# A change to a kernel

A Trainium2 kernel in Tile. Each change is traced through the code before it is run; then its result is given, and at the end why.

## The inputs

From the reference program:

~~~python
D_MODEL = 2048
BATCH = 1
SEQ = 128
DEPTH = 2
DEC_BATCH = 1
DEC_SEQ = 256
PAST_LEN = 128
GRID_W = 64
HEAD_DIM = 128
ROPE_QUARTER = HEAD_DIM // 4
ROPE_THETA = 10000.0
NORM_EPS = 1e-6
Q_BLOCK = 128
A_HEADS = 8
A_DK = 128
A_DV = 128
A_CHUNK = 32
A_W = A_HEADS * A_DV
B_HEADS = 8
B_KV_HEADS = 2
B_GROUP = B_HEADS // B_KV_HEADS
B_W = B_HEADS * HEAD_DIM
C_HEADS = 16
C_KV_HEADS = 4
C_GROUP = C_HEADS // C_KV_HEADS
C_W = C_HEADS * HEAD_DIM
WINDOW = 128
L0_SIZES = (A_HEADS * A_DK, A_HEADS * A_DK, A_HEADS * A_DK, A_W, A_W,
            B_W, B_KV_HEADS * HEAD_DIM, B_KV_HEADS * HEAD_DIM, B_W)
L0_IN = 3 * A_HEADS * A_DK + 2 * A_W + 2 * B_W + 2 * B_KV_HEADS * HEAD_DIM
L1_SIZES = (C_W, C_KV_HEADS * HEAD_DIM, C_KV_HEADS * HEAD_DIM, C_W)
L1_IN = 2 * C_W + 2 * C_KV_HEADS * HEAD_DIM
kernel_name = "hybrid_hgrn2_axialgqa_swa_prefix_dit_step"
_drawn_inputs = setup_inputs
def setup_inputs(seed: int = 0) -> dict:
    key = jax.random.key(seed)
    ks = jax.random.split(key, 32)
    D = D_MODEL
    def nrm(k, shape, s):
        return jax.random.normal(k, shape, jnp.float32) * s
    return {
        "x_prompt": nrm(ks[0], (BATCH, SEQ, D), 1.0),
        "x_sample": nrm(ks[1], (DEC_BATCH, DEC_SEQ, D), 1.0),
        "state_l0_hgrn": nrm(ks[2], (DEC_BATCH, 2, A_HEADS, A_DK, A_DV), 0.5),
        "cache_l0_k": nrm(ks[3], (DEC_BATCH, PAST_LEN, B_KV_HEADS, HEAD_DIM), 1.0),
        "cache_l0_v": nrm(ks[4], (DEC_BATCH, PAST_LEN, B_KV_HEADS, HEAD_DIM), 1.0),
        "cache_l1_k": nrm(ks[5], (DEC_BATCH, PAST_LEN, C_KV_HEADS, HEAD_DIM), 1.0),
        "cache_l1_v": nrm(ks[6], (DEC_BATCH, PAST_LEN, C_KV_HEADS, HEAD_DIM), 1.0),
        "c": nrm(ks[7], (DEC_BATCH, D), 1.0),
        "c_ctx": nrm(ks[8], (D,), 1.0),
        "lb_gamma": nrm(ks[9], (DEPTH + 1, 2, A_HEADS * A_DK), 0.1),
        "l0_norm": 1.0 + nrm(ks[10], (D,), 0.1),
        "l0_w_mod": nrm(ks[11], (D, 3 * D), D ** -0.5),
        "l0_b_mod": nrm(ks[12], (3 * D,), 0.02),
        "l0_w_in": nrm(ks[13], (D, L0_IN), D ** -0.5),
        "l0_w_out": nrm(ks[14], (A_W + B_W, D), (A_W + B_W) ** -0.5),
        "l0_a_onorm": 1.0 + nrm(ks[15], (A_DV,), 0.1),
        "l0_b_qnorm": 1.0 + nrm(ks[16], (HEAD_DIM,), 0.1),
        "l0_b_knorm": 1.0 + nrm(ks[17], (HEAD_DIM,), 0.1),
        "l1_norm": 1.0 + nrm(ks[18], (D,), 0.1),
        "l1_w_mod": nrm(ks[19], (D, 3 * D), D ** -0.5),
        "l1_b_mod": nrm(ks[20], (3 * D,), 0.02),
        "l1_w_in": nrm(ks[21], (D, L1_IN), D ** -0.5),
        "l1_w_out": nrm(ks[22], (C_W, D), C_W ** -0.5),
        "l1_c_qnorm": 1.0 + nrm(ks[23], (HEAD_DIM,), 0.1),
        "l1_c_knorm": 1.0 + nrm(ks[24], (HEAD_DIM,), 0.1),
        "l1_c_sink": nrm(ks[25], (C_HEADS,), 0.5),
    }
def setup_inputs(seed=0):
    import zlib
    import numpy as np
    out = dict(_drawn_inputs(seed))
    spreads = {}
    factors = {'state_l0_hgrn': 22.838,
     'cache_l0_k': 3.755,
     'cache_l0_v': 3.163,
     'l0_b_qnorm': 8.0,
     'l1_c_qnorm': 8.0,
     'l1_c_sink': 8.0}
    for name, (base, spread) in spreads.items():
        noise = np.random.default_rng([zlib.crc32(name.encode()), seed]).standard_normal(out[name].shape)
        drawn = base * np.exp(spread * noise) if base else spread * noise
        out[name] = jnp.asarray(drawn.astype(out[name].dtype))
    for name, factor in factors.items():
        out[name] = (out[name] * factor).astype(out[name].dtype)
    return out
~~~

## The kernel

This version passes the check below.

~~~python
from contextlib import ExitStack
import concourse.bass as bass
import concourse.tile as tile
from concourse import mybir
from concourse._compat import with_exitstack
F32 = mybir.dt.float32
F32R = mybir.dt.float32r
U8 = mybir.dt.uint8
AF = mybir.ActivationFunctionType
ALU = mybir.AluOpType
AX = mybir.AxisListType
P = 128
D = 2048
KT = D // P
T = 384
EPS = 1e-6
NEG = -1e30
BOOST = 100000
LATER = 200
RATE = 0.8
C_ID, C_ONE, C_SCAN, C_SEL, C_ALL = 0, 128, 256, 640, 642
C_NEG, C_COS, C_SIN, C_ALL2 = 0, 128, 384, 640
@with_exitstack
def trunk_kernel(ctx: ExitStack, tc: tile.TileContext, I, O):
    nc = tc.nc
    PSUM = bass.MemoryType.PSUM
    cpool = ctx.enter_context(tc.tile_pool(name="cpool", bufs=1))
    wpool = ctx.enter_context(tc.tile_pool(name="wpool", bufs=1))
    hpool = ctx.enter_context(tc.tile_pool(name="hpool", bufs=1))
    tpool = ctx.enter_context(tc.tile_pool(name="tpool", bufs=1))
    mpool = ctx.enter_context(tc.tile_pool(name="mpool", bufs=1))
    psm = ctx.enter_context(tc.tile_pool(name="psm", bufs=4, space=PSUM))
    psx = ctx.enter_context(tc.tile_pool(name="psx", bufs=4, space=PSUM))
    uid = [0]
    def nm(s):
        uid[0] += 1
        return f"{s}_{uid[0]}"
    def px():
        return psx.tile([P, 512], F32, tag="px", name=nm("px"))
    def t6(tag, dt=F32):
        return tpool.tile([P, 1536], dt, tag=f"t{tag}", name=nm(f"t{tag}"))
    def small(n, tag="sm", bufs=4):
        return mpool.tile([P, n], F32, tag=f"{tag}{n}", name=nm(tag), bufs=bufs)
    ct = cpool.tile([P, C_ALL], F32, name="ct")
    nc.sync.dma_start(ct, I["consts"])
    mk = cpool.tile([P, 4 * P], U8, name="mk")
    mkf = t6("K")[:, 0:4 * P]
    nc.scalar.dma_start(mkf, I["masks"])
    nc.vector.tensor_copy(mk, mkf)
    ident = ct[:, C_ID:C_ID + P]
    ones = ct[:, C_ONE:C_ONE + P]
    one1 = ct[:, C_ONE:C_ONE + 1]
    scanm = ct[:, C_SCAN:C_SCAN + T]
    sel = ct[:, C_SEL:C_SEL + 2]
    m_ge, m_le, m_gt, m_lt = (mk[:, i * P:(i + 1) * P] for i in range(4))
    nhalf = cpool.tile([P, 48], F32, name="nhalf")
    nc.vector.memset(nhalf, -0.5)
    def load_x(tag, g, eng):
        t = t6(tag).rearrange("p (b c) -> p b c", b=3)
        cs = slice(g * 512, (g + 1) * 512)
        eng.dma_start(t[:, 0, :], I["x_prompt"][0, :, cs])
        eng.dma_start(t[:, 1:3, :], I["x_sample"][0, :, cs].rearrange("(b p) c -> p b c", p=P))
        return t
    xs = [load_x("ABCD"[g], g, nc.sync) for g in range(4)]
    rowa = mpool.tile([P, P], F32, tag="p512", bufs=2, name="rowa")
    rowb = mpool.tile([P, P], F32, tag="p512", bufs=2, name="rowb")
    nc.scalar.dma_start(rowb[0:16, :], I["c_ctx"].rearrange("(k p) -> k p", p=P))
    nc.scalar.dma_start(rowb[16:32, :], I["c"][0].rearrange("(k p) -> k p", p=P))
    nc.scalar.dma_start(rowb[32:80, :], I["lb_gamma"].rearrange("i d (h p) -> (i d h) p", p=P))
    for l in range(2):
        nc.scalar.dma_start(rowa[64 * l:64 * l + 16, :], I[f"l{l}_norm"].rearrange("(k p) -> k p", p=P))
        nc.scalar.dma_start(rowa[64 * l + 16:64 * l + 64, :], I[f"l{l}_b_mod"].rearrange("(k p) -> k p", p=P))
    pt = px()
    nc.tensor.transpose(pt[:, 0:80], rowb[0:80, :], ident[0:80, 0:80])
    nc.tensor.transpose(pt[:, 128:256], rowa, ident)
    par = cpool.tile([P, 256], F32, name="par")
    nc.vector.tensor_copy(par[:, 0:80], pt[:, 0:80])
    nc.vector.tensor_copy(par[:, 128:256], pt[:, 128:256])
    gcol = [par[:, 128 + 64 * l:128 + 64 * l + 16] for l in range(2)]
    bcol = [par[:, 128 + 64 * l + 16:128 + 64 * l + 64] for l in range(2)]
    cs32 = t6("L")[:, 0:KT * 32].rearrange("p (k c) -> p k c", k=KT)
    nc.vector.memset(cs32, 0.0)
    th = small(32)
    nc.scalar.activation(th, par[:, 0:32], AF.Tanh, scale=0.5)
    nc.vector.scalar_tensor_tensor(out=th, in0=th, scalar=1.0, in1=par[:, 0:32], op0=ALU.add, op1=ALU.mult)
    csil = cpool.tile([P, KT, 2], F32, name="csil")
    thv = th.rearrange("p (c k) -> p k c", c=2)
    nc.vector.tensor_scalar(out=csil, in0=thv, scalar1=0.5, scalar2=None, op0=ALU.mult)
    nc.vector.tensor_copy(cs32[:, :, 0:2], csil)
    lbg = par[:, 32:80].rearrange("p (i c) -> p i c", i=3)
    lbm = small(16)
    nc.vector.tensor_tensor(out=lbm, in0=lbg[:, 0], in1=lbg[:, 1], op=ALU.max)
    nc.vector.tensor_tensor(out=lbm, in0=lbm, in1=lbg[:, 2], op=ALU.max)
    lbe = mpool.tile([P, 3, 16], F32, tag="lbe", name="lbe")
    nc.vector.tensor_tensor(out=lbe, in0=lbg, in1=lbm.unsqueeze(1).broadcast_to([P, 3, 16]), op=ALU.subtract)
    nc.scalar.activation(lbe, lbe, AF.Exp)
    lbs = small(16)
    nc.vector.tensor_tensor(out=lbs, in0=lbe[:, 0], in1=lbe[:, 1], op=ALU.add)
    nc.vector.tensor_tensor(out=lbs, in0=lbs, in1=lbe[:, 2], op=ALU.add)
    lb = cpool.tile([P, 16], F32, name="lb")
    nc.vector.reciprocal(lbs, lbs)
    nc.vector.tensor_tensor(out=lb, in0=lbe[:, 0], in1=lbs, op=ALU.mult)
    onh = cpool.tile([P, P], F32, name="onh")
    nc.scalar.dma_start(onh, I["l0_a_onorm"].partition_broadcast(P))
    nc.vector.tensor_scalar(out=onh, in0=onh, scalar1=0.5, scalar2=None, op0=ALU.mult)
    nsink = cpool.tile([P, 16], F32, name="nsink")
    nc.scalar.dma_start(nsink, I["l1_c_sink"].partition_broadcast(P))
    sink = cpool.tile([P, 16], F32, name="sink")
    nc.vector.tensor_copy(sink, nsink)
    nc.vector.tensor_scalar(out=nsink, in0=nsink, scalar1=-1.0, scalar2=None, op0=ALU.mult)
    def swap(out, a, b):
        for i in range(2):
            nc.vector.tensor_tensor(out=out[..., i, :], in0=a[..., 1 - i, :], in1=b[..., i, :], op=ALU.mult)
    def quart(ap):
        return ap.rearrange("p (a two q) -> p a two q", two=2, q=32)
    def rope_tables(w):
        wb = apool.tile([P, P], F32, tag=f"wb_{w[-5:]}", name=nm("wb"))
        nc.scalar.dma_start(wb, I[w].partition_broadcast(P))
        cw = apool.tile([P, 2, P], F32, tag=f"cw_{w[-5:]}", name=nm("cw"))
        sw = apool.tile([P, 2, P], F32, tag=f"sw_{w[-5:]}", name=nm("sw"))
        for b in range(2):
            nc.vector.tensor_tensor(out=cw[:, b], in0=cosb[:, b], in1=wb, op=ALU.mult)
            swap(quart(sw[:, b]), quart(wb), quart(sinb[:, b]))
        return wb, cw, sw
    modc = [cpool.tile([P, 48, 2], F32, name=f"modc{l}") for l in range(2)]
    acol = [cpool.tile([P, KT, 2], F32, name=f"acol{l}") for l in range(2)]
    def w_view(w, k0, nk, c0, n=512):
        return w[k0 * P:(k0 + nk) * P, c0:c0 + n].rearrange("(k p) c -> p k c", p=P)
    def mod_cols(l, k0, nk, cp):
        nc.vector.tensor_tensor(
            out=modc[l][:, k0:k0 + nk, :], in0=cp.rearrange("p (k c) -> p k c", c=2),
            in1=bcol[l][:, k0:k0 + nk].unsqueeze(2).broadcast_to([P, nk, 2]), op=ALU.add)
        if KT <= k0 < 2 * KT:
            q = slice(k0 - KT, k0 - KT + nk)
            nc.vector.scalar_tensor_tensor(
                out=acol[l][:, q, :], in0=modc[l][:, k0:k0 + nk, :], scalar=1.0,
                in1=gcol[l][:, q].unsqueeze(2).broadcast_to([P, nk, 2]), op0=ALU.add, op1=ALU.mult)
    def mod_eighth(e):
        for part in range(2):
            ps = px()
            for k4 in range(4):
                raw = wpool.tile([P, 4, 256], F32, tag="raw", bufs=5, name=nm("mraw"))
                nc.sync.dma_start(raw, w_view(I["l0_w_mod"], 4 * k4, 4, part * D + e * 256, 256))
                for j in range(4):
                    nc.tensor.matmul(ps[32 * j:32 * j + 32, 0:256], lhsT=cs32[:, 4 * k4 + j, :], rhs=raw[:, j],
                                     start=(k4 == 0), stop=(k4 == 3))
                if k4 == 3:
                    ev = mpool.tile([P, 256], F32, tag="t2", bufs=2, name=nm("ev"))
                    nc.scalar.copy(ev, ps[:, 0:256])
                    cp = px()
                    for b in range(2):
                        nc.tensor.matmul(cp[:, 2 * b:2 * b + 2], lhsT=ev[:, b * P:b * P + P], rhs=sel, start=True, stop=True)
                    mod_cols(0, part * KT + 2 * e, 2, cp[:, 0:4])
                yield
    mod_state = {}
    def mod_dve(l, grp, k2):
        w = I[f"l{l}_w_mod"]
        raw = wpool.tile([P, 2, 512], F32, tag="mraw", bufs=2, name=nm("mraw"))
        nc.sync.dma_start(raw, w_view(w, 2 * k2, 2, grp * 512))
        if k2 == 0:
            mod_state["acc"] = mpool.tile([P, 2, 512], F32, tag="acc", name=nm("acc"))
        acc = mod_state["acc"]
        for j in range(2):
            for c in range(2):
                s = csil[:, 2 * k2 + j, c:c + 1]
                if k2 == 0 and j == 0:
                    nc.vector.tensor_scalar(out=acc[:, c], in0=raw[:, j], scalar1=s, scalar2=None, op0=ALU.mult)
                else:
                    nc.vector.scalar_tensor_tensor(out=acc[:, c], in0=raw[:, j], scalar=s, in1=acc[:, c],
                                                   op0=ALU.mult, op1=ALU.add)
        if k2 == 7:
            cp = px()
            for b in range(4):
                for c in range(2):
                    nc.tensor.matmul(cp[:, 2 * b + c:2 * b + c + 1], lhsT=acc[:, c, b * P:b * P + P], rhs=one1,
                                     start=True, stop=True)
            mod_cols(l, 4 * grp, 4, cp[:, 0:8])
    background = [(l, grp, k2) for l, gs in ((0, range(8, 12)), (1, range(0, 12))) for grp in gs for k2 in range(8)]
    pump_state = [0, 0.0]
    def pump(rate):
        pump_state[1] += RATE
        while pump_state[1] >= 1.0 and pump_state[0] < len(background):
            with tc.high_priority(-LATER):
                mod_dve(*background[pump_state[0]])
            pump_state[0] += 1
            pump_state[1] -= 1.0
    def w_pieces(w, c0, q):
        for k2 in range(2):
            kt = 4 * q + 2 * k2
            with tc.high_priority(BOOST):
                raw = wpool.tile([P, 2, 512], F32, tag="raw", bufs=5, name=nm("raw"))
                nc.sync.dma_start(raw, w_view(w, kt, 2, c0))
                hi = wpool.tile([P, 2, 512], F32R, tag="whi", bufs=2, name=nm("whi"))
                nc.scalar.copy(hi, raw)
                lo = wpool.tile([P, 2, 512], F32R, tag="wlo", bufs=2, name=nm("wlo"))
                nc.vector.tensor_tensor(out=lo, in0=raw, in1=hi.bitcast(F32), op=ALU.subtract)
            yield kt, hi, lo
    def group_a(w, c0, hq, rate=None):
        ps = [psm.tile([P, 512], F32, tag="mm", name=nm("mm")) for _ in range(4)]
        for q in range(4):
            hh, hl = hq[q]
            for kt, hi, lo in w_pieces(w, c0, q):
                for c in range(4):
                    for k in range(2):
                        kq = kt + k - 4 * q
                        first, last = kt + k == 0, kt + k == KT - 1
                        wh, wl = hi[:, k, c * P:c * P + P], lo[:, k, c * P:c * P + P]
                        nc.tensor.matmul(ps[c][:, 0:T], lhsT=wh, rhs=hh[:, kq], start=first, stop=False)
                        nc.tensor.matmul(ps[c][:, 0:T], lhsT=wh, rhs=hl[:, kq], start=False, stop=False)
                        nc.tensor.matmul(ps[c][:, 0:T], lhsT=wl, rhs=hh[:, kq], start=False, stop=last)
            for _ in range(2):
                pump(rate)
        return ps
    def group_b(w, c0, hq, rate=None):
        ps = [psm.tile([P, 512], F32, tag="mm", name=nm("mm")) for _ in range(3)]
        for q in range(4):
            hh, hl = hq[q]
            for kt, hi, lo in w_pieces(w, c0, q):
                for b in range(3):
                    for k in range(2):
                        kq = kt + k - 4 * q
                        first, last = kt + k == 0, kt + k == KT - 1
                        xh, xl = hh[:, kq, b * P:b * P + P], hl[:, kq, b * P:b * P + P]
                        nc.tensor.matmul(ps[b], lhsT=xh, rhs=hi[:, k], start=first, stop=False)
                        nc.tensor.matmul(ps[b], lhsT=xh, rhs=lo[:, k], start=False, stop=False)
                        nc.tensor.matmul(ps[b], lhsT=xl, rhs=hi[:, k], start=False, stop=last)
            for _ in range(2):
                pump(rate)
        return ps
    def hq_tiles(q):
        return [hpool.tile([P, 4, T], F32R, tag=f"h{s}{q}", name=nm(f"h{s}{q}")) for s in ("h", "l")]
    def sum_sq(ss, x, g):
        for b in range(3):
            junk = mpool.tile([P, 512], F32, tag="junk", name=nm("junk"))
            nc.scalar.activation(junk, x[:, b, :], AF.Square, accum_out=ss[:, b, g:g + 1])
    def turn_x(x, xt, copy):
        for k in range(4):
            ps = px()
            for b in range(3):
                nc.tensor.transpose(ps[:, b * P:b * P + P], x[:, b, k * P:k * P + P], ident)
            copy(xt[:, k, :], ps[:, 0:T])
    def rpow(out, ss, n, eps):
        nc.vector.tensor_scalar(out=out, in0=ss, scalar1=1.0 / n, scalar2=eps, op0=ALU.mult, op1=ALU.add)
        nc.gpsimd.tensor_tensor(out=out, in0=out, in1=nhalf[:, 0:out.shape[1]], op=ALU.pow)
    def rstd_row(ss):
        r = small(3)
        nc.vector.tensor_reduce(out=r, in_=ss, axis=AX.X, op=ALU.add)
        rpow(r, r, D, EPS)
        dg = mpool.tile([P, 3, P], F32, tag="junk", name=nm("dg"))
        for b in range(3):
            nc.vector.tensor_scalar(out=dg[:, b], in0=ident, scalar1=r[:, b:b + 1], scalar2=None, op0=ALU.mult)
        ps = px()
        nc.tensor.matmul(ps[:, 0:T], lhsT=ones, rhs=dg.rearrange("p b t -> p (b t)"), start=True, stop=True)
        rb = mpool.tile([P, T], F32, tag="rb", name=nm("rb"))
        nc.scalar.copy(rb, ps[:, 0:T])
        return rb
    CT = ((0, slice(0, P)), (1, slice(P, T)))
    def modulate(l, q, xt, rb, hq=None, ks=range(4)):
        hh, hl = hq_tiles(q) if hq is None else hq
        for k in ks:
            kt = 4 * q + k
            t = mpool.tile([P, T], F32, tag="ht", bufs=2, name=nm("ht"))
            for c, s in CT:
                a, b = acol[l][:, kt, c:c + 1], modc[l][:, kt, c:c + 1]
                nc.vector.scalar_tensor_tensor(out=t[:, s], in0=xt[:, k, s], scalar=a, in1=rb[:, s],
                                               op0=ALU.mult, op1=ALU.mult)
                nc.scalar.activation(hh[:, k, s], t[:, s], AF.Identity, bias=b)
                nc.vector.scalar_tensor_tensor(out=hl[:, k, s], in0=t[:, s], scalar=b,
                                               in1=hh[:, k, s].bitcast(F32), op0=ALU.add, op1=ALU.subtract)
        return hh, hl
    def split(dst, k, src):
        nc.scalar.copy(dst[0][:, k], src)
        nc.vector.tensor_tensor(out=dst[1][:, k], in0=src, in1=dst[0][:, k].bitcast(F32), op=ALU.subtract)
    RS = 1.0 / P
    def k_prep(l, kv, kh, vv, tabs, pool, ck, cv):
        wb, cw, sw = tabs
        n = kh * P
        ss = small(3 * kh)
        for b in range(3):
            for h in range(kh):
                junk = mpool.tile([P, 512], F32, tag="junk", name=nm("junk"))
                nc.scalar.activation(junk[:, 0:P], kv[:, b, h * P:h * P + P], AF.Square,
                                     accum_out=ss[:, b * kh + h:b * kh + h + 1])
        rpow(ss, ss, P, EPS)
        kc = pool.tile([P, 512], F32, tag="ck", name=nm("ck"))
        nc.scalar.dma_start(kc[:, 0:n], ck[0].rearrange("s h d -> s (h d)"))
        for b in range(3):
            k3 = kv[:, b, 0:n].rearrange("p (h d) -> p h d", d=P)
            rb = ss[:, b * kh:(b + 1) * kh].unsqueeze(2).broadcast_to([P, kh, P])
            if b == 0:
                nc.vector.tensor_tensor(out=k3, in0=k3, in1=rb, op=ALU.mult)
                nc.vector.tensor_tensor(out=k3, in0=k3, in1=wb.unsqueeze(1).broadcast_to([P, kh, P]), op=ALU.mult)
            else:
                rope(kv[:, b, 0:n], kh, cw[:, b - 1], sw[:, b - 1])
                nc.vector.tensor_tensor(out=k3, in0=k3, in1=rb, op=ALU.mult)
        nc.scalar.dma_start(O[f"k{l}"][0].rearrange("s h d -> s (h d)"), kv[:, 0, 0:n])
        nc.scalar.dma_start(O[f"v{l}"][0].rearrange("s h d -> s (h d)"), vv[:, 0, :])
        kT = pool.tile([P, 4, 512], F32, tag="kT", name=nm("kT"))
        for h in range(kh):
            ps = px()
            for i, src in enumerate((kv[:, 1, :], kv[:, 2, :], kc, kv[:, 0, :])):
                nc.tensor.transpose(ps[:, i * P:i * P + P], src[:, h * P:h * P + P], ident)
            nc.scalar.copy(kT[:, h], ps)
        vc = pool.tile([P, 512], F32, tag="cv", name=nm("cv"))
        nc.scalar.dma_start(vc[:, 0:n], cv[0].rearrange("s h d -> s (h d)"))
        vs = [vv[:, 1, :], vv[:, 2, :], vc, vv[:, 0, :]]
        return kT, vs
    def rope(x, nh, cw, sw):
        x3 = x.rearrange("p (h d) -> p h d", d=P)
        t2 = mpool.tile([P, 512], F32, tag="t2", bufs=2, name=nm("t2"))
        xv = x.rearrange("p (h a two q) -> p h a two q", h=nh, two=2, q=32)
        tv = t2[:, 0:nh * P].rearrange("p (h a two q) -> p h a two q", h=nh, two=2, q=32)
        sv = sw.rearrange("p (a two q) -> p a two q", two=2, q=32).unsqueeze(1).broadcast_to([P, nh, 2, 2, 32])
        for i in range(2):
            nc.vector.tensor_tensor(out=tv[:, :, :, i, :], in0=xv[:, :, :, 1 - i, :], in1=sv[:, :, :, i, :], op=ALU.mult)
        nc.vector.tensor_tensor(out=x3, in0=x3, in1=cw.unsqueeze(1).broadcast_to([P, nh, P]), op=ALU.mult)
        nc.vector.tensor_tensor(out=x, in0=x, in1=t2[:, 0:nh * P], op=ALU.add)
    def q_prep(qr, tabs, tag):
        wb, cw, sw = tabs
        rs = small(12, "rs", 4)
        for b in range(3):
            for h in range(4):
                junk = mpool.tile([P, 512], F32, tag="junk", name=nm("junk"))
                nc.scalar.activation(junk[:, 0:P], qr[:, b, h * P:h * P + P], AF.Square,
                                     accum_out=rs[:, 4 * b + h:4 * b + h + 1])
        rpow(rs, rs, 1.0, P * EPS)
        nrs = small(12, "nrs", 4)
        nc.vector.tensor_scalar(out=nrs, in0=rs, scalar1=-1.0, scalar2=None, op0=ALU.mult)
        q3 = qr[:, 0, :].rearrange("p (h d) -> p h d", d=P)
        nc.vector.tensor_tensor(out=q3, in0=q3, in1=wb.unsqueeze(1).broadcast_to([P, 4, P]), op=ALU.mult)
        for b in (1, 2):
            rope(qr[:, b, :], 4, cw[:, b - 1], sw[:, b - 1])
        qT = t6(tag).rearrange("p (b c) -> p b c", b=3)
        for b in range(3):
            ps = px()
            for h in range(4):
                nc.tensor.transpose(ps[:, h * P:h * P + P], qr[:, b, h * P:h * P + P], ident)
            nc.scalar.copy(qT[:, b], ps)
        return qT, rs, nrs
    def attend(l, g, b, qT, rs, nrs, kT, vs, oT, pool, pttag):
        ks = (3,) if b == 0 else (0, 1, 2)
        n = P * len(ks)
        ptt = t6(pttag).rearrange("p (k c) -> p k c", k=3)
        for h in range(4):
            i = 4 * b + h
            s = px()
            nc.tensor.matmul(s[:, 0:n], lhsT=qT[:, b, h * P:h * P + P], rhs=kT[:, g, ks[0] * P:ks[0] * P + n],
                             start=True, stop=True)
            if l == 1 and b == 1:
                nc.vector.copy_predicated(s[:, P:2 * P], m_gt, neg)
            if l == 1 and b == 2:
                nc.vector.copy_predicated(s[:, 0:P], m_lt, neg)
            mx = small(1, "mx", 8)
            nc.vector.tensor_reduce(out=mx, in_=s[:, 0:n], axis=AX.X, op=ALU.max)
            nb = small(1, "nb", 8)
            if l == 0:
                nc.vector.tensor_scalar(out=nb, in0=mx, scalar1=nrs[:, i:i + 1], scalar2=None, op0=ALU.mult)
            else:
                sk = slice(4 * g + h, 4 * g + h + 1)
                nc.vector.tensor_scalar(out=nb, in0=mx, scalar1=nrs[:, i:i + 1], scalar2=nsink[:, sk],
                                        op0=ALU.mult, op1=ALU.min)
            p = pool.tile([P, T], F32, tag="p", bufs=3, name=nm("p"))
            sm = small(1, "sum", 8)
            nc.scalar.activation(p[:, 0:n], s[:, 0:n], AF.Exp, bias=nb, scale=rs[:, i:i + 1], accum_out=sm)
            if l == 1:
                es = small(1, "es", 8)
                nc.scalar.activation(es, sink[:, sk], AF.Exp, bias=nb)
                nc.vector.tensor_tensor(out=sm, in0=sm, in1=es, op=ALU.add)
            nc.vector.reciprocal(sm, sm)
            nc.vector.tensor_scalar(out=p[:, 0:n], in0=p[:, 0:n], scalar1=sm, scalar2=0.5, op0=ALU.mult, op1=ALU.mult)
            pp = px()
            for j in range(len(ks)):
                nc.tensor.transpose(pp[:, j * P:j * P + P], p[:, j * P:j * P + P], ident)
            nc.scalar.copy(ptt[:, 0:len(ks), h * P:h * P + P], pp[:, 0:n].rearrange("p (k c) -> p k c", c=P))
        o = px()
        for j, kb in enumerate(ks):
            nc.tensor.matmul(o, lhsT=vs[kb][:, g * P:g * P + P], rhs=ptt[:, j], start=(j == 0), stop=(j == len(ks) - 1))
        nc.scalar.copy(oT[:, :, b * P:b * P + P], o.rearrange("p (h t) -> p h t", h=4))
    def gate_fm(ps, out):
      with tc.high_priority(BOOST):
        nc.scalar.activation(out, ps, AF.Tanh, scale=0.5)
        nc.vector.scalar_tensor_tensor(out=out, in0=out, scalar=1.0, in1=ps, op0=ALU.add, op1=ALU.mult)
    ss0 = mpool.tile([P, 3, 4], F32, tag="ssx", name="ss0")
    xT = []
    for g in range(4):
        x = xs[g]
        sum_sq(ss0, x, g)
        xt = t6("EFGH"[g]).rearrange("p (k t) -> p k t", k=4)
        turn_x(x, xt, nc.vector.tensor_copy)
        xT.append(xt)
    rb0 = rstd_row(ss0)
    W0 = I["l0_w_in"]
    qs, vt = [None, None], [None, None]
    def fm_tile(tag):
        return t6(tag).rearrange("p (h t) -> p h t", t=T)
    def tm_tile(tag):
        return t6(tag).rearrange("p (b c) -> p b c", b=3)
    h0 = [hq_tiles(q) for q in range(4)]
    lf = [[fm_tile("AB"[g]) for g in range(2)], [fm_tile("CD"[g]) for g in range(2)]]
    def start_piece(d, g, e):
        raw = wpool.tile([P, 2, 512], F32, tag="mraw", bufs=2, name=nm("raw"))
        nc.sync.dma_start(raw, w_view(W0, 2 * e, 2, 1024 * (d + 1) + 512 * g))
        hi = wpool.tile([P, 2, 512], F32R, tag="whi", bufs=2, name=nm("whi"))
        nc.scalar.copy(hi, raw)
        lo = wpool.tile([P, 2, 512], F32R, tag="wlo", bufs=2, name=nm("wlo"))
        nc.vector.tensor_tensor(out=lo, in0=raw, in1=hi.bitcast(F32), op=ALU.subtract)
        hh, hl = h0[e // 2]
        acc = lf[d][g]
        for c in range(4):
            ps = psm.tile([P, 512], F32, tag="mm", name=nm("mm"))
            for k in range(2):
                kq = 2 * (e % 2) + k
                wh, wl = hi[:, k, c * P:c * P + P], lo[:, k, c * P:c * P + P]
                nc.tensor.matmul(ps[:, 0:T], lhsT=wh, rhs=hh[:, kq], start=(k == 0), stop=False)
                nc.tensor.matmul(ps[:, 0:T], lhsT=wh, rhs=hl[:, kq], start=False, stop=False)
                nc.tensor.matmul(ps[:, 0:T], lhsT=wl, rhs=hh[:, kq], start=False, stop=(k == 1))
            if e == 0:
                nc.scalar.copy(acc[:, c], ps[:, 0:T])
            else:
                nc.vector.tensor_tensor(out=acc[:, c], in0=acc[:, c], in1=ps[:, 0:T], op=ALU.add)
    def modulate_eighth(e):
        modulate(0, e // 2, xT[e // 2], rb0, h0[e // 2], (2 * (e % 2), 2 * (e % 2) + 1))
    for _ in mod_eighth(0):
        pass
    modulate_eighth(0)
    for e in range(8):
        nxt = mod_eighth(e + 1) if e < 7 else iter(())
        for g in range(2):
            for d in range(2):
                start_piece(d, g, e)
                next(nxt, None)
                next(nxt, None)
        for _ in nxt:
            pass
        if e < 7:
            modulate_eighth(e + 1)
    for g in range(2):
        for d in range(2):
            e = lf[d][g]
            nc.vector.tensor_scalar(out=e, in0=e, scalar1=-1.0, scalar2=44.0, op0=ALU.mult, op1=ALU.min)
            nc.scalar.activation(e, e, AF.Exp)
    def evict_q(ps, q):
        for h in range(4):
            gate_fm(ps[h][:, 0:T], q[:, h])
        nc.vector.tensor_scalar(out=q, in0=q, scalar1=0.5, scalar2=None, op0=ALU.mult)
    def evict_tm(ps, t):
        with tc.high_priority(BOOST):
            for b in range(3):
                nc.scalar.copy(t[:, b], ps[b])
    hg_ctx = ctx.enter_context(ExitStack())
    gpool = hg_ctx.enter_context(tc.tile_pool(name="hgpool", bufs=1))
    attz = [gpool.tile([P, 3, P], F32, name=f"attz{d}") for d in range(2)]
    for d in range(2):
        nc.vector.memset(attz[d], 0.0)
    sso = cpool.tile([P, 2, 3, 4], F32, name="sso")
    def log_f(g):
        for d in range(2):
            e = lf[d][g]
            l1 = fm_tile("K")
            for h in range(4):
                hd = d * 8 + 4 * g + h
                nc.scalar.activation(l1[:, h], e[:, h], AF.Ln, bias=one1, scale=lb[:, hd:hd + 1])
            nc.scalar.activation(e, e, AF.Ln, bias=one1)
            nc.vector.tensor_tensor(out=e, in0=l1, in1=e, op=ALU.subtract)
    def hgrn_head(hd):
        g, h = divmod(hd, 4)
        q = qs[g][:, h]
        hc = slice(h * P, h * P + P)
        s0 = gpool.tile([P, 2, P], F32, tag="s0", bufs=2, name=nm("s0"))
        nc.scalar.dma_start(s0, I["state_l0_hgrn"][0, :, hd].rearrange("s k v -> k s v"))
        att = gpool.tile([P, 3, P], F32, tag="att", name=nm("att"))
        kt_ps = px()
        Q, dts = [], []
        for d in range(2):
            fs, sc = (0, 1) if d == 0 else (1, 0)
            hg = gpool.tile([P, 4, T], F32, tag="hg", bufs=2, name=nm("hg"))
            C, Kf, Ep, Em = (hg[:, i] for i in range(4))
            Q128, K4 = Ep, Kf
            x = lf[d][g][:, h]
            if d == 0:
                nc.vector.tensor_tensor_scan(out=C, data0=scanm, data1=x, initial=0.0, op0=ALU.mult, op1=ALU.add)
            else:
                nc.vector.tensor_tensor_scan(out=C[:, ::-1], data0=scanm, data1=x[:, ::-1], initial=0.0,
                                             op0=ALU.mult, op1=ALU.add)
            nc.scalar.activation(Kf, x, AF.Exp)
            nc.vector.tensor_scalar(out=Kf, in0=Kf, scalar1=-1.0, scalar2=1.0, op0=ALU.mult, op1=ALU.add)
            C6 = C.rearrange("p (s t) -> p s t", t=64)
            ea = C6[:, :, 31:32] if d == 0 else C6[:, :, 32:33]
            nc.vector.tensor_tensor(out=x.rearrange("p (s t) -> p s t", t=64), in0=C6, in1=ea.broadcast_to([P, 6, 64]),
                                    op=ALU.subtract)
            dd = small(12, "dd", 4).rearrange("p (s two) -> p s two", two=2)
            nc.scalar.activation(dd, C6[:, :, 31::32] if d == 0 else C6[:, :, 0:33:32], AF.Exp)
            nc.scalar.activation(Ep, x, AF.Exp)
            nc.scalar.activation(Em, x, AF.Exp, scale=-1.0)
            b6 = lambda a, i: a.rearrange("p (b s) i -> p b s i", s=2)[:, :, i, :]
            dA, d64 = (dd[:, :, 0:1], dd[:, :, 1:2]) if d == 0 else (dd[:, :, 1:2], dd[:, :, 0:1])
            E6 = Ep.rearrange("p (s t) -> p s t", t=64)
            dB = E6[:, :, 63:64] if d == 0 else E6[:, :, 0:1]
            Qr, Kr = C, Em
            nc.vector.tensor_tensor(out=Qr, in0=Ep, in1=q, op=ALU.mult)
            nc.vector.tensor_tensor(out=Kr, in0=Em, in1=Kf, op=ALU.mult)
            v4 = lambda a: a.rearrange("p (b s t) -> p b s t", s=2, t=64)
            Qx = x[:, 0:192].rearrange("p (b t) -> p b t", t=64)
            Kx = x[:, 192:384].rearrange("p (b t) -> p b t", t=64)
            def mulb(out, a, f, n):
                nc.vector.tensor_tensor(out=out, in0=a, in1=f.broadcast_to([P, n, 64]), op=ALU.mult)
            mulb(Qx, v4(Qr)[:, :, sc], b6(dA, sc), 3)
            mulb(Kx, v4(Kr)[:, :, fs], b6(dB, fs), 3)
            kb = slice(0, 2) if d == 0 else slice(0, 3, 2)
            mulb(v4(K4)[:, kb, sc], v4(Kr)[:, kb, sc], b6(dB, sc)[:, kb], 2)
            mulb(v4(K4)[:, kb, fs], Kx[:, kb], b6(d64, sc)[:, kb], 2)
            mulb(v4(Q128)[:, 1:3, fs], v4(Qr)[:, 1:3, fs], b6(dA, fs)[:, 1:3], 2)
            mulb(v4(Q128)[:, 1:3, sc], Qx[:, 1:3], b6(d64, fs)[:, 1:3], 2)
            dt = small(1, "dt", 4)
            b1 = 1 + d
            nc.vector.tensor_tensor(out=dt, in0=d64[:, 2 * b1], in1=d64[:, 2 * b1 + 1], op=ALU.mult)
            m1 = px()
            for b in range(3):
                bs = slice(b * P, b * P + P)
                nc.tensor.matmul(m1[:, bs], lhsT=Kr[:, bs], rhs=Qr[:, bs], start=True, stop=True)
            for b in range(3):
                o0 = b * P + 64 * sc
                nc.tensor.matmul(m1[64 * fs:64 * fs + 64, o0:o0 + 64], lhsT=Kx[:, b], rhs=Qx[:, b], start=True, stop=True)
            nc.vector.copy_predicated(attz[d], (m_ge, m_le)[d].unsqueeze(1).broadcast_to([P, 3, P]),
                                      m1[:, 0:T].rearrange("p (b t) -> p b t", b=3))
            for i, b in enumerate((0, b1)):
                nc.tensor.transpose(kt_ps[:, (2 * d + i) * P:(2 * d + i) * P + P], K4[:, b * P:b * P + P], ident)
            Q.append(Q128)
            dts.append(dt)
        nc.vector.tensor_tensor(out=att, in0=attz[0], in1=attz[1], op=ALU.add)
        k4t = gpool.tile([P, 4, P], F32, tag="k4t", name=nm("k4t"))
        nc.scalar.copy(k4t.rearrange("p i s -> p (i s)"), kt_ps)
        u = px()
        for i, b in enumerate((0, 1, 0, 2)):
            nc.tensor.matmul(u[:, i * P:i * P + P], lhsT=k4t[:, i], rhs=vt[g][:, b, hc], start=True, stop=True)
        uv = u.rearrange("p (d i v) -> p d i v", d=2, i=2)
        so = gpool.tile([P, 2, P], F32, tag="so", name=nm("so"))
        nc.scalar.copy(so, uv[:, :, 0])
        nc.scalar.dma_start(O["state"][0, :, hd].rearrange("s k v -> k s v"), so)
        s1 = gpool.tile([P, 2, P], F32, tag="s1", name=nm("s1"))
        for d in range(2):
            nc.vector.scalar_tensor_tensor(out=s1[:, d], in0=s0[:, d], scalar=dts[d], in1=uv[:, d, 1],
                                           op0=ALU.mult, op1=ALU.add)
        o = px()
        for b in range(3):
            bs = slice(b * P, b * P + P)
            nc.tensor.matmul(o[:, bs], lhsT=att[:, b], rhs=vt[g][:, b, hc], start=True, stop=(b == 0))
            if b:
                fst = b - 1
                nc.tensor.matmul(o[:, bs], lhsT=Q[fst][:, bs], rhs=s0[:, fst], start=False, stop=False)
                nc.tensor.matmul(o[:, bs], lhsT=Q[1 - fst][:, bs], rhs=s1[:, 1 - fst], start=False, stop=True)
        for b in range(3):
            junk = mpool.tile([P, 512], F32, tag="junk", name=nm("junk"))
            nc.scalar.activation(junk[:, 0:P], o[:, b * P:b * P + P], AF.Square, accum_out=sso[:, g, b, h:h + 1])
        nc.vector.tensor_copy(vt[g][:, :, hc], o[:, 0:T].rearrange("p (b v) -> p b v", b=3))
    for g in range(2):
        qs[g] = fm_tile("EF"[g])
        evict_q(group_a(W0, 512 * g, h0), qs[g])
        vt[g] = tm_tile("GH"[g])
        evict_tm(group_b(W0, 3072 + 512 * g, h0), vt[g])
        log_f(g)
        for h in range(4):
            hgrn_head(4 * g + h)
    hg_ctx.close()
    apool = ctx.enter_context(tc.tile_pool(name="apool", bufs=1))
    ct2 = apool.tile([P, C_ALL2], F32, name="ct2")
    nc.scalar.dma_start(ct2, I["consts2"])
    neg = ct2[:, C_NEG:C_NEG + P]
    cosb = ct2[:, C_COS:C_COS + 256].rearrange("p (b d) -> p b d", b=2)
    sinb = ct2[:, C_SIN:C_SIN + 256].rearrange("p (b d) -> p b d", b=2)
    tabq = rope_tables("l0_b_qnorm")
    tabk = rope_tables("l0_b_knorm")
    kv0 = tm_tile("M")
    evict_tm(group_b(W0, 6144, h0), kv0)
    kT0, vs0 = k_prep(0, kv0, 2, kv0[:, :, 256:512], tabk, apool, I["cache_l0_k"], I["cache_l0_v"])
    oB = []
    for g in range(2):
        qr = tm_tile("KL"[g])
        evict_tm(group_b(W0, 5120 + 512 * g, h0), qr)
        qT, rs, nrs = q_prep(qr, tabq, "EF"[g])
        ot = fm_tile("AB"[g])
        for b in range(3):
            attend(0, g, b, qT, rs, nrs, kT0, vs0, ot, apool, "CD"[b % 2])
        oB.append(ot)
    oA = []
    for g in range(2):
        G = tm_tile("KL"[g])
        ps = group_b(W0, 4096 + 512 * g, h0)
        for b in range(3):
            gate_fm(ps[b], G[:, b])
            g4 = G[:, b].rearrange("p (h v) -> p h v", h=4)
            nc.vector.tensor_tensor(out=g4, in0=g4, in1=onh.unsqueeze(1).broadcast_to([P, 4, P]), op=ALU.mult)
        r = small(12)
        rpow(r, sso[:, g].rearrange("p b h -> p (b h)"), P, EPS)
        o4 = vt[g].rearrange("p b (h v) -> p (b h) v", h=4)
        nc.vector.tensor_tensor(out=o4, in0=o4, in1=r.unsqueeze(2).broadcast_to([P, 12, P]), op=ALU.mult)
        nc.vector.tensor_tensor(out=vt[g], in0=vt[g], in1=G, op=ALU.mult)
        oA.append(vt[g])
    o0 = [None] * 4
    for g in range(2):
        ps = group_a(W0, 6656 + 512 * g, h0)
        for h in range(4):
            G = mpool.tile([P, T], F32, tag="ht", bufs=2, name=nm("gt"))
            gate_fm(ps[h][:, 0:T], G)
            nc.vector.tensor_tensor(out=oB[g][:, h], in0=oB[g][:, h], in1=G, op=ALU.mult)
    for g in range(2):
        o0[g] = hq_tiles(g)
        for h in range(4):
            ps = px()
            for b in range(3):
                nc.tensor.transpose(ps[:, b * P:b * P + P], oA[g][:, b, h * P:h * P + P], ident)
            split(o0[g], h, ps[:, 0:T])
    for g in range(2):
        o0[2 + g] = hq_tiles(2 + g)
        for h in range(4):
            split(o0[2 + g], h, oB[g][:, h])
    y1d = tc.dram_tile([T, D], F32, name="y1d")
    def gate_rows(l, g):
        gb = mpool.tile([P, 2, 512], F32, tag="acc", name=nm("gb"))
        for c in range(2):
            dg = mpool.tile([P, 4, P], F32, tag="t2", bufs=2, name=nm("dg"))
            for k in range(4):
                kk = 32 + 4 * g + k
                nc.vector.tensor_scalar(out=dg[:, k], in0=ident, scalar1=modc[l][:, kk, c:c + 1], scalar2=None, op0=ALU.mult)
            ps = px()
            nc.tensor.matmul(ps, lhsT=ones, rhs=dg.rearrange("p k c -> p (k c)"), start=True, stop=True)
            nc.scalar.copy(gb[:, c], ps)
        return gb
    ss1 = mpool.tile([P, 3, 4], F32, tag="ssx", name="ss1")
    yT = []
    for g in range(4):
        x = load_x("CD"[g % 2], g, nc.scalar)
        gb = gate_rows(0, g)
        ps = group_b(I["l0_w_out"], 512 * g, o0)
        y = tm_tile("AB"[g % 2])
        for b in range(3):
            with tc.high_priority(BOOST):
                nc.vector.tensor_tensor(out=y[:, b], in0=ps[b], in1=gb[:, min(b, 1)], op=ALU.mult)
            nc.vector.tensor_tensor(out=y[:, b], in0=y[:, b], in1=x[:, b], op=ALU.add)
        sum_sq(ss1, y, g)
        nc.scalar.dma_start(y1d[:, 512 * g:512 * g + 512].rearrange("(b p) c -> p b c", p=P), y)
        yt = fm_tile("EFGH"[g])
        turn_x(y, yt, nc.scalar.copy)
        yT.append(yt)
    while pump_state[0] < 12 * 8:
        mod_dve(*background[pump_state[0]])
        pump_state[0] += 1
    rb1 = rstd_row(ss1)
    h1 = [modulate(1, q, yT[q], rb1) for q in range(4)]
    tabq = rope_tables("l1_c_qnorm")
    tabk = rope_tables("l1_c_knorm")
    W1 = I["l1_w_in"]
    k1 = tm_tile("A")
    evict_tm(group_b(W1, 2048, h1), k1)
    v1 = tm_tile("M")
    evict_tm(group_b(W1, 2560, h1), v1)
    kT1, vs1 = k_prep(1, k1, 4, v1, tabk, apool, I["cache_l1_k"], I["cache_l1_v"])
    oC = []
    for g in range(4):
        qr = tm_tile("BC"[g % 2])
        evict_tm(group_b(W1, 512 * g, h1), qr)
        qT, rs, nrs = q_prep(qr, tabq, "D")
        ot = fm_tile("EFGH"[g])
        for b in range(3):
            attend(1, g, b, qT, rs, nrs, kT1, vs1, ot, apool, "KL"[b % 2])
        oC.append(ot)
    for g in range(4):
        ps = group_a(W1, 3072 + 512 * g, h1)
        for h in range(4):
            G = mpool.tile([P, T], F32, tag="ht", bufs=2, name=nm("gt"))
            gate_fm(ps[h][:, 0:T], G)
            nc.vector.tensor_tensor(out=oC[g][:, h], in0=oC[g][:, h], in1=G, op=ALU.mult)
    o1 = []
    for g in range(4):
        o1.append(hq_tiles(g))
        for h in range(4):
            split(o1[g], h, oC[g][:, h])
    while pump_state[0] < len(background):
        mod_dve(*background[pump_state[0]])
        pump_state[0] += 1
    for g in range(4):
        y = tm_tile("CD"[g % 2])
        nc.scalar.dma_start(y, y1d[:, 512 * g:512 * g + 512].rearrange("(b p) c -> p b c", p=P))
        gb = gate_rows(1, g)
        ps = group_b(I["l1_w_out"], 512 * g, o1)
        for b in range(3):
            t = mpool.tile([P, 512], F32, tag="t2", bufs=2, name=nm("t2"))
            nc.vector.tensor_tensor(out=t, in0=ps[b], in1=gb[:, min(b, 1)], op=ALU.mult)
            nc.vector.tensor_tensor(out=y[:, b], in0=y[:, b], in1=t, op=ALU.add)
            cs = slice(512 * g, 512 * g + 512)
            dst = O["y_prompt"][0, :, cs] if b == 0 else O["y_sample"][0, (b - 1) * P:b * P, cs]
            nc.scalar.dma_start(dst, y[:, b])
_INS = ['x_prompt', 'x_sample', 'state_l0_hgrn', 'cache_l0_k', 'cache_l0_v', 'cache_l1_k', 'cache_l1_v', 'c', 'c_ctx',
        'lb_gamma', 'l0_norm', 'l0_w_mod', 'l0_b_mod', 'l0_w_in', 'l0_w_out', 'l0_a_onorm', 'l0_b_qnorm', 'l0_b_knorm',
        'l1_norm', 'l1_w_mod', 'l1_b_mod', 'l1_w_in', 'l1_w_out', 'l1_c_qnorm', 'l1_c_knorm', 'l1_c_sink']
_OUTS = [("y_prompt", (1, 128, 2048)), ("y_sample", (1, 256, 2048)), ("state", (1, 2, 8, 128, 128)),
         ("k0", (1, 128, 2, 128)), ("v0", (1, 128, 2, 128)), ("k1", (1, 128, 4, 128)), ("v1", (1, 128, 4, 128))]
def _constants():
    import numpy as np
    t = np.zeros((P, C_ALL), np.float32)
    t[:, C_ID:C_ID + P] = np.eye(P)
    t[:, C_ONE:C_ONE + P] = 1.0
    t2 = np.zeros((P, C_ALL2), np.float32)
    t2[:, C_NEG:C_NEG + P] = NEG
    t[:, C_SCAN:C_SCAN + T] = (np.arange(T) % 64 != 0).astype(np.float32)
    for c in range(2):
        t[c::32, C_SEL + c][:4] = 1.0
    inv = (np.float32(10000.0) ** (-np.arange(32, dtype=np.float32) / np.float32(32))).astype(np.float32)
    pos = np.arange(256)
    ar = (pos // 64).astype(np.float32)[:, None] * inv
    ac = (pos % 64).astype(np.float32)[:, None] * inv
    ang = np.concatenate([ar, ar, ac, ac], axis=-1)
    sgn = np.where((np.arange(P) // 32) % 2 == 0, -1.0, 1.0).astype(np.float32)
    t2[:, C_COS:C_COS + 256] = np.cos(ang).reshape(2, P, P).transpose(1, 0, 2).reshape(P, 256)
    t2[:, C_SIN:C_SIN + 256] = (np.sin(ang) * sgn).reshape(2, P, P).transpose(1, 0, 2).reshape(P, 256)
    r, c = np.arange(P)[:, None], np.arange(P)[None, :]
    m = np.concatenate([c >= r, c <= r, c > r, c < r], axis=1).astype(np.float32)
    return t, t2, m
def _program(shapes):
    import concourse.bacc as _bacc
    nc = _bacc.Bacc("TRN2", target_bir_lowering=False, num_devices=1)
    I = {n: nc.dram_tensor(f"in_{n}_dram", s, d, kind="ExternalInput").ap() for n, (s, d) in shapes.items()}
    O = {n: nc.dram_tensor(f"out_{i}_dram", s, F32, kind="ExternalOutput").ap() for i, (n, s) in enumerate(_OUTS)}
    with tile.TileContext(nc) as tc:
        trunk_kernel(tc, I, O)
    return nc
def kernel(**inputs):
    import numpy as _np
    from concourse.bass_utils import run_bass_kernel_spmd as _run
    consts, consts2, masks = _constants()
    arrays = {f"in_{n}_dram": _np.ascontiguousarray(inputs[n]) for n in _INS}
    arrays["in_consts_dram"], arrays["in_consts2_dram"], arrays["in_masks_dram"] = consts, consts2, masks
    shapes = {n[3:-5]: (a.shape, mybir.dt.from_np(a.dtype)) for n, a in arrays.items()}
    r = _run(_program(shapes), [arrays], core_ids=[0])
    return tuple(r.results[0][f"out_{i}_dram"] for i in range(len(_OUTS)))
~~~

## The check

Each version is built for the chip and then run in the instruction-level simulator with its race detector on. The run must end, and the outputs must be finite and agree with the reference within bounds. A version can fail by a data race, a semaphore race, a deadlock, NaN or inf, wrong values, a read of memory that it has not written, or a refusal by the build. The simulator fills memory that was never written with NaN and refuses most reads of bytes that still belong to an earlier tile. Tile gives a tile its slot at its first write; tiles of one tag take their slots in the order in which the code first writes them, while other ready work may be reordered; a deadlock over slots is found when the kernel is built.

## Change 1, to the kernel above

~~~diff
--- before.py
+++ after.py
@@ -17,6 +17,8 @@
 NEG = -1e30
 BOOST = 100000
 LATER = 200
+RATE2 = 0.5
+ON_PE = [(1, g) for g in range(8)]
 RATE = 0.8
 C_ID, C_ONE, C_SCAN, C_SEL, C_ALL = 0, 128, 256, 640, 642
 C_NEG, C_COS, C_SIN, C_ALL2 = 0, 128, 384, 640
@@ -78,7 +80,7 @@
     nc.vector.tensor_copy(par[:, 128:256], pt[:, 128:256])
     gcol = [par[:, 128 + 64 * l:128 + 64 * l + 16] for l in range(2)]
     bcol = [par[:, 128 + 64 * l + 16:128 + 64 * l + 64] for l in range(2)]
-    cs32 = t6("L")[:, 0:KT * 32].rearrange("p (k c) -> p k c", k=KT)
+    cs32 = cpool.tile([P, KT * 32], F32, name="cs32").rearrange("p (k c) -> p k c", k=KT)
     nc.vector.memset(cs32, 0.0)
     th = small(32)
     nc.scalar.activation(th, par[:, 0:32], AF.Tanh, scale=0.5)
@@ -135,55 +137,70 @@
             nc.vector.scalar_tensor_tensor(
                 out=acol[l][:, q, :], in0=modc[l][:, k0:k0 + nk, :], scalar=1.0,
                 in1=gcol[l][:, q].unsqueeze(2).broadcast_to([P, nk, 2]), op0=ALU.add, op1=ALU.mult)
+    def mod_pe(l, k0, tag, bufs):
+        ps = px()
+        for k4 in range(4):
+            raw = wpool.tile([P, 4, 256], F32, tag=tag, bufs=bufs, name=nm("mraw"))
+            nc.sync.dma_start(raw, w_view(I[f"l{l}_w_mod"], 4 * k4, 4, k0 * P, 256))
+            for j in range(4):
+                nc.tensor.matmul(ps[32 * j:32 * j + 32, 0:256], lhsT=cs32[:, 4 * k4 + j, :], rhs=raw[:, j],
+                                 start=(k4 == 0), stop=(k4 == 3))
+            if k4 == 3:
+                ev = mpool.tile([P, 256], F32, tag="t2", bufs=2, name=nm("ev"))
+                nc.scalar.copy(ev, ps[:, 0:256])
+                cp = px()
+                for b in range(2):
+                    nc.tensor.matmul(cp[:, 2 * b:2 * b + 2], lhsT=ev[:, b * P:b * P + P], rhs=sel, start=True, stop=True)
+                mod_cols(l, k0, 2, cp[:, 0:4])
+            yield
     def mod_eighth(e):
-        for part in range(2):
-            ps = px()
-            for k4 in range(4):
-                raw = wpool.tile([P, 4, 256], F32, tag="raw", bufs=5, name=nm("mraw"))
-                nc.sync.dma_start(raw, w_view(I["l0_w_mod"], 4 * k4, 4, part * D + e * 256, 256))
-                for j in range(4):
-                    nc.tensor.matmul(ps[32 * j:32 * j + 32, 0:256], lhsT=cs32[:, 4 * k4 + j, :], rhs=raw[:, j],
-                                     start=(k4 == 0), stop=(k4 == 3))
-                if k4 == 3:
-                    ev = mpool.tile([P, 256], F32, tag="t2", bufs=2, name=nm("ev"))
-                    nc.scalar.copy(ev, ps[:, 0:256])
-                    cp = px()
-                    for b in range(2):
-                        nc.tensor.matmul(cp[:, 2 * b:2 * b + 2], lhsT=ev[:, b * P:b * P + P], rhs=sel, start=True, stop=True)
-                    mod_cols(0, part * KT + 2 * e, 2, cp[:, 0:4])
-                yield
-    mod_state = {}
-    def mod_dve(l, grp, k2):
+        yield from mod_pe(0, 2 * e, "raw", 5)
+        yield from mod_pe(0, KT + 2 * e, "raw", 5)
+    def mod_dve(l, grp):
         w = I[f"l{l}_w_mod"]
-        raw = wpool.tile([P, 2, 512], F32, tag="mraw", bufs=2, name=nm("mraw"))
-        nc.sync.dma_start(raw, w_view(w, 2 * k2, 2, grp * 512))
-        if k2 == 0:
-            mod_state["acc"] = mpool.tile([P, 2, 512], F32, tag="acc", name=nm("acc"))
-        acc = mod_state["acc"]
-        for j in range(2):
-            for c in range(2):
-                s = csil[:, 2 * k2 + j, c:c + 1]
-                if k2 == 0 and j == 0:
-                    nc.vector.tensor_scalar(out=acc[:, c], in0=raw[:, j], scalar1=s, scalar2=None, op0=ALU.mult)
-                else:
-                    nc.vector.scalar_tensor_tensor(out=acc[:, c], in0=raw[:, j], scalar=s, in1=acc[:, c],
-                                                   op0=ALU.mult, op1=ALU.add)
-        if k2 == 7:
-            cp = px()
-            for b in range(4):
+        acc = mpool.tile([P, 2, 512], F32, tag="acc", name=nm("acc"))
+        for k2 in range(8):
+            raw = wpool.tile([P, 2, 512], F32, tag="mraw", bufs=2, name=nm("mraw"))
+            nc.sync.dma_start(raw, w_view(w, 2 * k2, 2, grp * 512))
+            for j in range(2):
                 for c in range(2):
-                    nc.tensor.matmul(cp[:, 2 * b + c:2 * b + c + 1], lhsT=acc[:, c, b * P:b * P + P], rhs=one1,
-                                     start=True, stop=True)
-            mod_cols(l, 4 * grp, 4, cp[:, 0:8])
-    background = [(l, grp, k2) for l, gs in ((0, range(8, 12)), (1, range(0, 12))) for grp in gs for k2 in range(8)]
+                    s = csil[:, 2 * k2 + j, c:c + 1]
+                    if k2 == 0 and j == 0:
+                        nc.vector.tensor_scalar(out=acc[:, c], in0=raw[:, j], scalar1=s, scalar2=None, op0=ALU.mult)
+                    else:
+                        nc.vector.scalar_tensor_tensor(out=acc[:, c], in0=raw[:, j], scalar=s, in1=acc[:, c],
+                                                       op0=ALU.mult, op1=ALU.add)
+            if k2 == 7:
+                cp = px()
+                for b in range(4):
+                    for c in range(2):
+                        nc.tensor.matmul(cp[:, 2 * b + c:2 * b + c + 1], lhsT=acc[:, c, b * P:b * P + P], rhs=one1,
+                                         start=True, stop=True)
+                mod_cols(l, 4 * grp, 4, cp[:, 0:8])
+            yield
+    def mod_any(l, grp):
+        if (l, grp) in ON_PE:
+            yield from mod_pe(l, 4 * grp, "mraw", 2)
+            yield from mod_pe(l, 4 * grp + 2, "mraw", 2)
+        else:
+            yield from mod_dve(l, grp)
+    def units(groups):
+        for l, grp in groups:
+            yield from mod_any(l, grp)
+    background = units([(0, g) for g in range(8, 12)] + [(1, 4 * p + g) for g in range(4) for p in range(2)]
+                       + [(1, g) for g in range(8, 12)])
     pump_state = [0, 0.0]
     def pump(rate):
-        pump_state[1] += RATE
-        while pump_state[1] >= 1.0 and pump_state[0] < len(background):
+        pump_state[1] += RATE if pump_state[0] < 96 else RATE2
+        while pump_state[1] >= 1.0:
             with tc.high_priority(-LATER):
-                mod_dve(*background[pump_state[0]])
+                next(background, None)
             pump_state[0] += 1
             pump_state[1] -= 1.0
+    def pump_to(n):
+        while pump_state[0] < n:
+            next(background, None)
+            pump_state[0] += 1
     def w_pieces(w, c0, q):
         for k2 in range(2):
             kt = 4 * q + 2 * k2
@@ -642,9 +659,7 @@
         yt = fm_tile("EFGH"[g])
         turn_x(y, yt, nc.scalar.copy)
         yT.append(yt)
-    while pump_state[0] < 12 * 8:
-        mod_dve(*background[pump_state[0]])
-        pump_state[0] += 1
+    pump_to(96)
     rb1 = rstd_row(ss1)
     h1 = [modulate(1, q, yT[q], rb1) for q in range(4)]
     tabq = rope_tables("l1_c_qnorm")
@@ -675,9 +690,7 @@
         o1.append(hq_tiles(g))
         for h in range(4):
             split(o1[g], h, oC[g][:, h])
-    while pump_state[0] < len(background):
-        mod_dve(*background[pump_state[0]])
-        pump_state[0] += 1
+    pump_to(128)
     for g in range(4):
         y = tm_tile("CD"[g % 2])
         nc.scalar.dma_start(y, y1d[:, 512 * g:512 * g + 512].rearrange("(b p) c -> p b c", p=P))
~~~

### Trace

1. Hunks in order.
   - Constants: `RATE2 = 0.5` and `ON_PE`, eight layer-1 groups.
   - `cs32` moves from tag `tL` of tpool to its own tile `[P, 512]` F32 in cpool.
   - `mod_pe` generalises the old `mod_eighth` body. It uses one `px` bank held over three yields, raw `[P,4,256]` on a given tag, `ev` on tag `t2`, and a second `px` tile `cp`.
   - `mod_dve` becomes a generator using tag `acc` (1 buffer) and `mraw` (2 buffers).
   - `mod_any`, `units` and the generator `background` replace the list.
   - `pump` changes rate at 96, and `pump_to` replaces both while loops.

2. Generator counting. Does each `next` run the same piece as before? `mod_dve` yields after each `k2`, with the `k2 == 7` tail before its yield, so a group takes 8 units. `mod_pe` yields 4 times and a group calls it twice, so also 8. `units` covers 4 groups (32 units), then 8 groups (to 96), then 4 groups (to 128). Unit 95 runs the last `mod_cols` of group 7 before it yields, so `pump_to(96)` completes every shift and scale column of layer 1. The `high_priority` block encloses one `next` and is left before the next. This closes.

3. Columns. With g=0..3 and p=0,1 the order is 0,4,1,5,2,6,3,7. `mod_pe(l, 4*grp, …)` and `mod_pe(l, 4*grp + 2, …)` write k0 = 0,2 for group 0, 16,18 for group 4 and 28,30 for group 7. Together they cover `modc[1][:, 0:32]`. `acol` takes q = k0-16, from 0 to 16. Read before `h1`: all written. The gates are groups 8 to 11, k0 = 32 to 44, and `gate_rows` reads `32 + 4*g + k`. For layer 0, eleven group calls precede the first `gate_rows(0, …)`: 88 pumps at 0.8 make about 70 units, above the 32 needed. For layer 1, ten calls after `pump_to(96)` give 80 × 0.5 = 40 units, above 32; `next(background, None)` tolerates the excess. These reads have their writers.

4. Matmul arithmetic of `mod_pe` for layer 1. For k4=0, j=0..3 the output is partitions 0-31, 32-63, 64-95 and 96-127 of columns 0:256, with `start=True` once in each. The PSUM page of the Trainium skill says the bits are cleared per bank and quadrant, so the four groups do not clear each other. At k4=3, `ev` reads 128 written partitions. `sel` sums rows c, c+32, c+64 and c+96. `lhsT` is 32 columns, zero apart from columns 0 and 1, from the memset and the copy of `csil`. Correct values.

5. `mod_eighth(e)` uses k0 = 2e and 16+2e with tag `raw`, 5 buffers, eight yields. The same columns and order as `part * KT + 2 * e`. Closed.

6. Could a `px` bank held over yields starve the foreground? The tag has 4 slots. While `ps` of a PE unit is held, later foreground tiles rotate over three. `hgrn_head` holds `kt_ps` beside one `m1`, then `u`, then `o`; `attend` holds `s` or `pp`, then `o`. Two suffice. The PE unit waits only on `mraw` slots, which return after its own matmuls, so it finishes independently of those tiles. At k4=3 `ev` waits on `t2` slots of earlier `rope` or `gate_rows` uses, which finish by themselves. No cycle appears.

7. Tag `acc`. Does `gb` collide with an open accumulation? During the layer-0 output loop units 70 to 95 are PE groups, which take no `acc`. In the layer-1 output loop all 128 units are done. Less contention than before.

8. Legality of the new uses. `cs32` is an F32 SBUF operand in matmul with F32 `raw`, at most 32 output partitions per quadrant, and the moving operand is 256 wide. `cs32` is now persistent, so late PE units do not keep tag `tL` occupied, which `tm_tile("KL"[g])` reuses. The move is needed so that tag `tL` is free for that tile, but it adds 2048 bytes per partition to a permanent pool, and tag `tL` remains in use by `tm_tile("KL"[g])`, so nothing is returned.

9. Space in bytes per partition, tiles padded to 32 bytes.
   - cpool: ct 2592, mk 512, nhalf 192, par 1024, csil 128, lb 64, onh 512, sinks 128, modc 768, acol 256, sso 96: 6272. With `cs32`: 8320.
   - wpool: raw 5×4096, whi, wlo and mraw 2×4096 each: 45056.
   - hpool: 8×6144 = 49152.
   - tpool: tags A-H, K, L, M, 11×6144 = 67584.
   - mpool: p512 1024, sm32 512, sm16 256, lbe 192, t2 4096, acc 4096, junk 2048, sm3 128, rb 1536, ht 3072, sm6 128, sm12 256, rs, nrs and dd 768, dt 128, mx, nb, sum and es 1024, ssx 64: 19328.
   - Sum of the permanent pools: 189440.

10. Phase pools. hgpool: attz 3072, s0 2048, att 1536, hg 12288, k4t 2048, so and s1 2048 = 23040, total 212480. apool: ct2 2560, wb 1024, cw 2048, sw 2048, ck 2048, cv 2048, kT 8192, p 4608 = 24576, total 214016.

11. The SBUF page of the Trainium skill gives 224 KiB less 16 KiB of descriptor scratch, about 208 KiB or 212992 bytes. The original came to 211968, which fits by 1024. The changed kernel's hgpool phase fits by 512, but the apool phase needs 214016, over by 1024. `hg_ctx.close()` already returns the earlier pool, and no other tag shrinks: `[P,4,256]` and `[P,2,512]` are both 4096 bytes. The remaining doubt is the exact limit and padding; unpadded small tiles would save about 1.4 KiB.

12. Weighing. Dataflow, counts, PSUM flags and slot order close in steps 2 to 8. The fault met first is the allocation of apool beyond the partition, before any instruction runs and on every schedule. The expected outcome is a refusal for lack of space.

Verdict before the run: the build refuses it (chance of passing: 17 in 100).

### Result

The version was refused by the build.

~~~text
ValueError: Not enough space for pool "apool" with 24 kb per partition, max_allocated=0 in MemoryType.SB. There was 22.84375 kb per partition left
  Pool allocated at kernel.py:582
  line 747, in kernel: r = _run(_program(shapes), [arrays], core_ids=[0])
  line 738, in _program: trunk_kernel(tc, I, O)
~~~

## Trying a fix

Step 11 found this fault: "apool" asks for the 24 kb that step 10 adds up, and 22.84375 kb is left. A repair must free 1184 bytes in that phase. `scanm` in cpool holds 1536 bytes that only `hgrn_head` reads, so it belongs in hgpool.

~~~diff
--- before.py
+++ after.py
@@ -21,5 +21,5 @@
 ON_PE = [(1, g) for g in range(8)]
 RATE = 0.8
-C_ID, C_ONE, C_SCAN, C_SEL, C_ALL = 0, 128, 256, 640, 642
+C_ID, C_ONE, C_SCAN, C_SEL, C_ALL = 0, 128, 258, 256, 642
 C_NEG, C_COS, C_SIN, C_ALL2 = 0, 128, 384, 640
 @with_exitstack
@@ -44,6 +44,6 @@
     def small(n, tag="sm", bufs=4):
         return mpool.tile([P, n], F32, tag=f"{tag}{n}", name=nm(tag), bufs=bufs)
-    ct = cpool.tile([P, C_ALL], F32, name="ct")
-    nc.sync.dma_start(ct, I["consts"])
+    ct = cpool.tile([P, C_SCAN], F32, name="ct")
+    nc.sync.dma_start(ct, I["consts"][:, 0:C_SCAN])
     mk = cpool.tile([P, 4 * P], U8, name="mk")
     mkf = t6("K")[:, 0:4 * P]
@@ -53,5 +53,4 @@
     ones = ct[:, C_ONE:C_ONE + P]
     one1 = ct[:, C_ONE:C_ONE + 1]
-    scanm = ct[:, C_SCAN:C_SCAN + T]
     sel = ct[:, C_SEL:C_SEL + 2]
     m_ge, m_le, m_gt, m_lt = (mk[:, i * P:(i + 1) * P] for i in range(4))
@@ -467,4 +466,6 @@
     hg_ctx = ctx.enter_context(ExitStack())
     gpool = hg_ctx.enter_context(tc.tile_pool(name="hgpool", bufs=1))
+    scanm = gpool.tile([P, T], F32, name="scanm")
+    nc.scalar.dma_start(scanm, I["consts"][:, C_SCAN:C_SCAN + T])
     attz = [gpool.tile([P, 3, P], F32, name=f"attz{d}") for d in range(2)]
     for d in range(2):
~~~

Shrinking `ct` from 2592 to 1056 bytes raises the space left from 23392 to 24928 bytes. The apool takes 24576, and hgpool grows from 23040 to 24576, so each phase fits with 352 to spare. The persistent `cs32` and the PE units stay. The new risks are the sliced loads and a slot or schedule fault of the interleaved PE units that the refusal hid; the counts in steps 2 to 7 make one unlikely. Chance of passing: 86 in 100.

The patched version passed the check.

The run confirms that the patched version builds and passes, in the simulator and not on a chip. The patch cures the fault: `cs32` stays persistent, the PE units stay, and no ordering is dropped. By the sizes in the code it leaves 352 bytes in each phase. It gives up one load of the constants, split into two. Another place to mend is `bufs=5` of tag `raw`, at the price of one prefetch buffer; that version was not run.

## Why change 1 failed

The deciding rule is that a pool must fit in what the open pools leave. The rule and the room left come from the message, and the sizes come from the code. `apool` itself did not grow. Before the change, `cs32` borrowed tag `tL`, which other tiles keep at full size anyway, so it cost nothing. The passing kernel had a margin of 864 bytes, smaller than the 2048 that the new tile takes.

On a chip. The build refuses this version, so no program exists and nothing reaches a chip.

The trace in hindsight. Steps 8 to 11 decided it: the persistent `cs32`, no return from tag `tL`, and the `apool` sum.

Step 11 is false in its margins. Its "212992 bytes" as the limit is 160 too high: 189440 held plus 23392 left is 212832. So "over by 1024" is 1184, the original's "fits by 1024" is 864, and the `hgpool` phase's "fits by 512" is 352. The sums of steps 9 and 10 recount correctly.

The refusal settles the step's doubt over limit and padding, but it does not test step 6, since the pool was refused while the kernel was being traced. The patched version does: it keeps `LATER = 200` and the interleaved PE units, and it builds and passes, so no deadlock over slots was hidden behind the refusal. Step 6 is false where it says that the PE unit "waits only on `mraw` slots": its `ps` and, at `k4 == 3`, its `cp` each need a `px` slot too, so the unit does share a tag with the foreground tiles.

To carry over. When a change moves a tile out of a shared tag into a pool that stays open, add its bytes to every later phase and check whether the old tag shrinks. Near the limit, do the sum in bytes for each phase pool and leave room for a small reserve beyond the nominal 16 KiB.
